# A change to a kernel

A Trainium2 kernel in Tile. Each change is traced through the code before it is run; then its result is given, and at the end why.

## The inputs

From the reference program:

~~~python
D_MODEL = 1024
BATCH = 1
SEQ = 256
DEPTH = 2
CTX_LEN = 256
GRID_W = 64
HEAD_DIM = 64
ROPE_THETA = 10000.0
EPS = 1e-6
Q_BLOCK = 128
N_BRANCH = 4
BRANCH_WIDTH = 256
A_HEADS = 4
A_KV_HEADS = 2
B_HEADS = 4
B_Q_RANK = 256
B_KV_RANK = 128
B_NOPE = 64
B_ROPE = 32
B_V = 64
C_HEADS = 4
C_KV_HEADS = 2
WINDOW = 128
WIN_BLOCK = 128
POOL_WINDOWS = (2, 4, 8, 16)
POOL_GROUPS = 4
POOL_DIM = 64
D_FF = ((8 * D_MODEL + 3 * 256 - 1) // (3 * 256)) * 256
IN_SPLITS = (A_HEADS * HEAD_DIM, A_KV_HEADS * HEAD_DIM, A_KV_HEADS * HEAD_DIM,
             B_Q_RANK, B_KV_RANK, B_ROPE,
             C_HEADS * HEAD_DIM, C_KV_HEADS * HEAD_DIM, C_KV_HEADS * HEAD_DIM,
             POOL_GROUPS * POOL_DIM, N_BRANCH * D_MODEL)
D_IN = sum(IN_SPLITS)
kernel_name = 'hybrid_prefix_diffusion_block'
_drawn_inputs = setup_inputs
def setup_inputs(seed: int = 0) -> dict:
    key = jax.random.key(seed)
    ks = iter(jax.random.split(key, 32))
    f32 = jnp.float32
    L = DEPTH
    def nrm(shape, fan_in):
        return jax.random.normal(next(ks), shape, f32) * fan_in ** -0.5
    def gain(shape, noise=0.02):
        return 1.0 + noise * jax.random.normal(next(ks), shape, f32)
    return {
        'x': jax.random.normal(next(ks), (BATCH, SEQ, D_MODEL), f32),
        'c': jax.random.normal(next(ks), (BATCH, D_MODEL), f32),
        'ctx': jax.random.normal(next(ks), (BATCH, CTX_LEN, D_MODEL), f32),
        'c_ctx': jax.random.normal(next(ks), (D_MODEL,), f32),
        'ada_w': nrm((L, D_MODEL, 6 * D_MODEL), D_MODEL),
        'ada_b': 0.02 * jax.random.normal(next(ks), (L, 6 * D_MODEL), f32),
        'mix_pre_g': gain((L, D_MODEL)),
        'mix_post_g': gain((L, D_MODEL)),
        'ffn_pre_g': gain((L, D_MODEL)),
        'ffn_post_g': gain((L, D_MODEL)),
        'w_in': nrm((L, D_MODEL, D_IN), D_MODEL),
        'a_qn_g': gain((L, HEAD_DIM)),
        'a_kn_g': gain((L, HEAD_DIM)),
        'b_qa_g': gain((L, B_Q_RANK)),
        'b_kva_g': gain((L, B_KV_RANK)),
        'b_w_qb': nrm((L, B_Q_RANK, B_HEADS * (B_NOPE + B_ROPE)), B_Q_RANK),
        'b_w_kvb': nrm((L, B_KV_RANK, B_HEADS * (B_NOPE + B_V)), B_KV_RANK),
        'c_sink': jax.random.normal(next(ks), (L, C_HEADS), f32),
        'd_w_pool': nrm((L, POOL_GROUPS, POOL_DIM, POOL_DIM), POOL_DIM),
        'd_scale': gain((L, POOL_GROUPS * POOL_DIM), 0.1),
        'w_branch': nrm((L, N_BRANCH, BRANCH_WIDTH, D_MODEL), BRANCH_WIDTH),
        'w_out': nrm((L, D_MODEL, D_MODEL), D_MODEL),
        'w_ffn1': nrm((L, D_MODEL, D_FF), D_MODEL),
        'w_ffn3': nrm((L, D_MODEL, D_FF), D_MODEL),
        'w_ffn2': nrm((L, D_FF, D_MODEL), D_FF),
    }
def setup_inputs(seed=0):
    import zlib
    import numpy as np
    out = dict(_drawn_inputs(seed))
    spreads = {}
    factors = {'mix_pre_g': 3.89,
     'mix_post_g': 3.946,
     'ffn_pre_g': 3.545,
     'ffn_post_g': 4.506,
     'a_qn_g': 8.0,
     'a_kn_g': 8.0,
     'b_qa_g': 8.0,
     'b_kva_g': 8.0,
     'c_sink': 8.0}
    for name, (base, spread) in spreads.items():
        noise = np.random.default_rng([zlib.crc32(name.encode()), seed]).standard_normal(out[name].shape)
        drawn = base * np.exp(spread * noise) if base else spread * noise
        out[name] = jnp.asarray(drawn.astype(out[name].dtype))
    for name, factor in factors.items():
        out[name] = (out[name] * factor).astype(out[name].dtype)
    return out
~~~

## The kernel

This version passes the check below. Parts that the changes do not touch are left out, as marked.

~~~python
from contextlib import ExitStack
import numpy as np
import concourse.bass as bass
import concourse.tile as tile
from concourse import mybir
F = mybir.dt.float32
R = mybir.dt.float32r
BF = mybir.dt.bfloat16
AF = mybir.ActivationFunctionType
ALU = mybir.AluOpType
AX = mybir.AxisListType
D = 1024
NK = 8
LAYERS = 2
D_FF = 2816
NF = D_FF // 128
# ... lines 17 to 22 stand in the diff
    row, col = (t // 64).astype(np.float32), (t % 64).astype(np.float32)
    def rope(rot):
        n = rot // 4
        inv = np.float32(10000.0) ** (-np.arange(n, dtype=np.float32) / np.float32(n))
        ang = np.concatenate([row[:, None] * inv, col[:, None] * inv], axis=-1).astype(np.float32)
        c, s = np.cos(ang).astype(np.float32), np.sin(ang).astype(np.float32)
        return np.concatenate([c, c, -s, s], axis=-1)
    def tok(a):
        return np.ascontiguousarray(a.reshape(2, 128, -1).transpose(1, 0, 2))
    r64, r32 = tok(rope(64)), tok(rope(32))
    pool = np.zeros((4, 256, 256), np.float32)
    for g, w in enumerate((2, 4, 8, 16)):
# ... lines 35 to 40 left out
    mask = np.zeros((128, 2, 128), np.float32)
    mask[:, 0][i[None, :] > i[:, None]] = NEG
    mask[:, 1][i[None, :] < i[:, None]] = NEG
    return {"rope64": r64, "rope32": r32, "pool": pool, "mask": mask, "ident": np.eye(128, dtype=np.float32)}
class Backbone:
    def __init__(self, tc, ctx, d):
        self.tc, self.nc, self.d = tc, tc.nc, d
        p = lambda name, bufs=1, **k: ctx.enter_context(tc.tile_pool(name=name, bufs=bufs, **k))
        self.const = p("const")
        self.wp = p("w")
        self.hp = p("h")
        self.mp = p("m")
        self.ap_ = p("ada")
        self.small = p("small", 5)
        self.psg = p("psg", 4, space=bass.MemoryType.PSUM)
        self.psa = p("psa", 4, space=bass.MemoryType.PSUM)
    def act(self, out, in_, func=AF.Copy, **k):
        return self.nc.scalar.activation(out, in_, func, **k)
    def tt(self, out, a, b, op):
        return self.nc.vector.tensor_tensor(out=out, in0=a, in1=b, op=op)
    def ts(self, out, a, s1, s2=None, op0=ALU.mult, op1=ALU.add):
        if s2 is None:
            return self.nc.vector.tensor_scalar(out=out, in0=a, scalar1=s1, scalar2=None, op0=op0)
        return self.nc.vector.tensor_scalar(out=out, in0=a, scalar1=s1, scalar2=s2, op0=op0, op1=op1)
    def stt(self, out, a, s, b, op0, op1):
        return self.nc.vector.scalar_tensor_tensor(out=out, in0=a, scalar=s, in1=b, op0=op0, op1=op1)
    def split(self, h, l, src, scale=None):
        if scale is None:
            self.act(h, src)
            self.tt(l, src, h.bitcast(F), ALU.subtract)
        else:
            self.act(h, src, scale=scale)
            self.stt(l, src, scale, h.bitcast(F), ALU.mult, ALU.subtract)
    def sm(self, n, tag):
        return self.small.tile([128, n], F, tag=tag, name=tag)
# ... lines 76 to 81 left out
    def wload(self, src, nk, n):
        raw = self.wp.tile([128, 1024], F, tag="raw", name="raw", bufs=3)
# ... lines 84 to 86 left out
        for k0 in range(0, nk, step):
            m = min(step, nk - k0)
            h = self.wp.tile([128, 512], R, tag="wh", name="wh", bufs=WB)
            l = self.wp.tile([128, 512], R, tag="wl", name="wl", bufs=WB)
            self.split(h[:, 0:m * n], l[:, 0:m * n], rv[:, k0:k0 + m].rearrange("p k n -> p (k n)"))
            out += [(h[:, i * n:(i + 1) * n], l[:, i * n:(i + 1) * n]) for i in range(m)]
        return out
    def wunit(self, w, c0, n, k0=0, nk=NK):
        v = w.rearrange("(k p) n -> p k n", p=128)
        out = []
        for k in range(k0, k0 + nk, 4):
            m = min(4, k0 + nk - k)
            out += self.wload(v[:, k:k + m, c0:c0 + n], m, n)
        return out
    def gemm(self, jobs, nk):
        for k in range(nk):
            for ps, lhs, rhs, opens in jobs:
                (ah, al), (bh, bl) = lhs[k], rhs[k]
                mm, last = self.nc.tensor.matmul, k == nk - 1
                mm(ps, ah, bh, start=k == 0 and opens, stop=False, skip_group_check=True)
                mm(ps, ah, bl, start=False, stop=False, skip_group_check=True)
                mm(ps, al, bh, start=False, stop=last, skip_group_check=True)
    def gemm1(self, ps, lhs, rhs):
        self.gemm([(ps, lhs, rhs, True)], len(lhs))
    def tr(self, out, in_):
        k = in_.shape[0]
        self.nc.tensor.transpose(out, in_, self.ident[0:k, 0:k])
    def pg(self):
        return self.psg.tile([128, 512], F, tag="g", name="g")
    def pa(self):
        return self.psa.tile([128, 512], F, tag="a", name="a")
    def setup(self):
        nc, d, c = self.nc, self.d, self.const
        t = lambda shape, name, dt=F: c.tile(shape, dt, name=name, tag=name)
        self.ident = t([128, 128], "ident")
        nc.sync.dma_start(self.ident, d["ident"])
# ... lines 123 to 129 stand in the diff
        self.mhalf = t([128, 8], "mhalf")
        nc.vector.memset(self.mhalf, -0.5)
        ps = self.pa()
        self.tr(ps[:, 0:16], cin)
        th, u = t([128, 16], "silu_t"), t([128, 16], "silu_u")
        self.cs = t([128, 2, 8], "cs")
        self.act(th, ps[:, 0:16], AF.Tanh, scale=0.5)
        self.stt(u, th, 1.0, ps[:, 0:16], ALU.add, ALU.mult)
        self.ts(self.cs.rearrange("p a b -> p (a b)"), u, 0.5)
    def setup2(self):
        nc, d, c = self.nc, self.d, self.const
        t = lambda shape, name, dt=F: c.tile(shape, dt, name=name, tag=name)
        g = nc.gpsimd.dma_start
        self.cols = []
        for l in range(LAYERS):
# ... lines 145 to 154 left out
            ps = self.pa()
            self.tr(ps[:, 0:85], vin)
            col = t([128, 85], f"cols{l}")
            self.act(col, ps[:, 0:85])
            self.cols.append(dict(mix=col[:, 0:8], ffn=col[:, 8:16], ada=col[:, 16:64], ds=col[:, 64:66],
# ... lines 160 to 165 left out
        self.mask, self.identb = t([128, 2, 128], "mask", BF), t([128, 128], "identb", BF)
        nc.vector.tensor_copy(self.mask, mf)
        nc.vector.tensor_copy(self.identb, self.ident)
    def layer_consts(self, l):
# ... lines 170 to 172 left out
        gk = t([128, 2, 64], "gk")
        g(gk[:, 0], d["a_qn_g"][l].partition_broadcast(128))
        g(gk[:, 1], d["a_kn_g"][l].partition_broadcast(128))
        self.gk = gk
        self.rg = t([128, 2, 2, 128], "rg")
        for tt in range(2):
            self.tt(self.rg[:, tt, :, 0:64], gk, self.r64[:, tt:tt + 1, 0:64].to_broadcast([128, 2, 64]), ALU.mult)
            for a, b in ((0, 32), (32, 0)):
                self.tt(self.rg[:, tt, :, 64 + a:96 + a], gk[:, :, b:b + 32],
                        self.r64[:, tt:tt + 1, 64 + a:96 + a].to_broadcast([128, 2, 32]), ALU.mult)
        self.sink, self.nsink = t([128, 4], "sink"), t([128, 4], "nsink")
        g(self.sink, d["c_sink"][l].partition_broadcast(128))
        self.ts(self.nsink, self.sink, -1.0)
        wpl = t([128, 2, 128], "wpl")
# ... lines 187 to 190 left out
        self.wpl = wpl
    def ada_first(self):
        w = self.d["ada_w"][0].rearrange("(k p) n -> p k n", p=128)
        ps = [self.pg() for _ in range(4)]
        for k in range(NK):
            for j in range(2):
                raw = self.wp.tile([128, 1024], F, tag="raw", name="raw", bufs=3)
                self.nc.sync.dma_start(raw, w[:, k, j * D:(j + 1) * D])
                for h in range(2):
                    self.nc.tensor.matmul(ps[2 * j + h][0:2], self.cs[:, :, k], raw[:, h * 512:(h + 1) * 512],
                                          start=k == 0, stop=k == NK - 1)
        out = []
        for j in range(2):
            pt = self.pa()
            v = pt[:, 0:16].rearrange("p (k s) -> p k s", s=2)
            for h in range(2):
                row = self.ap_.tile([128, 512], F, tag="acc", name="row", bufs=2)
                (self.act if h else self.nc.vector.tensor_copy)(row[0:2], ps[2 * j + h][0:2])
                for k in range(4):
                    self.tr(v[:, 4 * h + k], row[0:2, k * 128:(k + 1) * 128])
            out.append(v)
        return out
    def ada_cols(self, l, j, streams):
        out = {s: self.const.tile([128, NK], F, tag=f"ada{l}{j}{s}", name="adac") for s in streams}
        self.mod.update({(l, j, s): out[s] for s in streams})
        w = self.d["ada_w"][l].rearrange("(k p) n -> p k n", p=128)
# ... lines 217 to 243 stand in the diff
        sc = self.mod[l, o + 1, s]
        self.stt(sc, sc, 1.0, self.cols[l][which], ALU.add, ALU.mult)
        return sc, self.mod[l, o, s]
    def gate_rows(self, l, which, streams):
        out = {}
        j, post = {"mix": (2, "mixp"), "ffn": (5, "ffnp")}[which]
        for s in streams:
            g = out[s] = self.tp.tile([128, D], F, tag="G", name="G", bufs=2)
            col = self.mod[l, j, s]
            self.tt(col, col, self.cols[l][post], ALU.mult)
            parts = [self.small.tile([128, NK], dt, tag="gc" + n, name="gc" + n) for dt, n in ((R, "h"), (R, "l"))]
            self.split(parts[0], parts[1], col)
            for h in range(2):
                ps = self.pa()
                for i, p in enumerate(parts):
                    dg = self.wp.tile([128, 512], R, tag="wl" if i else "wh", name="dg", bufs=WB)
                    for k in range(4):
                        self.ts(dg[:, k * 128:(k + 1) * 128], self.ident, p[:, 4 * h + k:4 * h + k + 1].bitcast(F))
                    self.nc.tensor.matmul(ps, self.onesr, dg, start=i == 0, stop=i == 1)
                self.act(g[:, h * 512:h * 512 + 512], ps)
        return out
    def prenorm(self, s, xt, ab, h):
        a, b = ab
        xs = []
        for x in xt:
            ss, sq = self.sm(1, "ssn"), self.tp.tile([128, D], F, tag="sq", name="sq", bufs=1)
            self.act(sq, x, AF.Square, accum_out=ss)
            r = self.rstd(ss, 1, D, "n")
            y = self.tp.tile([128, D], F, tag="xs", name="xs", bufs=2)
            self.ts(y, x, r)
            xs.append(y)
        c = slice(s * 256, s * 256 + 256)
        for k in range(0, NK, 2):
            ps = self.pa()
            for i in range(2):
                for t in range(2):
                    self.tr(ps[:, i * 256 + t * 128:i * 256 + (t + 1) * 128], xs[t][:, (k + i) * 128:(k + i + 1) * 128])
            for i in range(2):
                t = self.tp.tile([128, 256], F, tag="hm", name="hm", bufs=2)
                self.act(t, ps[:, i * 256:(i + 1) * 256], AF.Identity, scale=a[:, k + i:k + i + 1], bias=b[:, k + i:k + i + 1])
                self.split(h[k + i][0][:, c], h[k + i][1][:, c], t)
    def h_tiles(self, name):
        return [tuple(self.hp.tile([128, 512], R, tag="h", name=name, bufs=16) for _ in range(2)) for _ in range(NK)]
    def cols_of(self, h, c):
        return [(a[:, c], b[:, c]) for a, b in h]
# ... lines 289 to 295 stand in the diff
            jobs = []
            for s in grp:
                ps = self.pg()
                for t in range(2):
                    out[s, t] = ps[:, 256 * t:256 * t + n]
                    jobs.append((out[s, t], self.cols_of(h, self.tok(s, t)), w, t == 0))
            self.gemm(jobs, nk)
# ... lines 303 to 329 stand in the diff
                sq = self.qp.tile([128, 6, 64], F, tag="zt", name="zsq", bufs=2)
                self.tt(sq[:, 0:n], zz, zz, ALU.mult)
                ss = self.sm(8, "ssq")
                self.nc.vector.reduce_sum(ss[:, 0:n], sq[:, 0:n], axis=AX.X)
                r = self.rstd(ss[:, 0:n], n, 64, "q")
                self.tt(zz, zz, r.unsqueeze(2).to_broadcast([128, n, 64]), ALU.mult)
                if s == 1:
                    for a, b, j in ((h0, 4, 0), (4, 6, 1)):
                        if b > a:
                            self.tt(z[:, a:b], z[:, a:b], self.gk[:, j:j + 1].to_broadcast([128, b - a, 64]), ALU.mult)
# ... lines 340 to 368 stand in the diff
        t2 = self.qp.tile([128, 6, 64], F, tag="zt", name="zt", bufs=2)
        for a, b, tab in parts:
            w = b - a
            bc = lambda x, m: x.to_broadcast([128, w, m])
            self.tt(t2[:, a:b, 0:h], z[:, a:b, h:n], bc(tab[:, :, n:n + h], h), ALU.mult)
            self.tt(t2[:, a:b, h:n], z[:, a:b, 0:h], bc(tab[:, :, n + h:2 * n], h), ALU.mult)
# ... lines 375 to 453 stand in the diff
        bw = self.group().rearrange("p a b -> p (a b)")
        wq = [bw[:, 768 * i:768 * i + 768].rearrange("p (k n) -> p k n", k=2) for i in range(2)]
        wk = [bw[:, 1536 + 512 * i:2048 + 512 * i] for i in range(2)]
        raw = self.wp.tile([128, 1024], F, tag="raw", name="raw", bufs=3)
        vq = raw[:, 0:768].rearrange("p (k n) -> p k n", k=2)
        nc.sync.dma_start(vq, self.d["b_w_qb"][l].rearrange("(k p) n -> p k n", p=128))
        for k in range(2):
            x = vq[:, k].rearrange("p (h e) -> p h e", h=4)
            for (a, b), (o, n) in (((0, 64), (0, 256)), ((64, 96), (256, 128))):
                y = [w[:, k, o:o + n].rearrange("p (h e) -> p h e", h=4) for w in wq]
                self.split(y[0], y[1], x[:, :, a:b])
        raw = self.wp.tile([128, 1024], F, tag="raw", name="raw", bufs=3)
        nc.sync.dma_start(raw[:, 0:512], self.d["b_w_kvb"][l])
        x = raw[:, 0:512].rearrange("p (h e) -> p h e", h=4)
        for i in range(2):
            y = [w[:, 256 * i:256 * i + 256].rearrange("p (h e) -> p h e", h=4) for w in wk]
            self.split(y[0], y[1], x[:, :, 64 * i:64 * i + 64])
        qT4 = self.group()
        kvT = self.qp.tile([128, 2, 512], R, tag="kvT", name="kvT")
        qT = [(qT4[:, 0], qT4[:, 1]), (qT4[:, 2], qT4[:, 3]), (kvT[:, 0], kvT[:, 1])]
        def latent(ps, n, s, t, slot):
            sq = self.qp.tile([128, 256], F, tag="zt", name="lsq", bufs=2)
            ss = self.sm(1, "ssl")
            self.act(sq[:, 0:n], ps[:, 0:n], AF.Square, accum_out=ss)
            r = self.rstd(ss, 1, n, "l")
            y = self.qp.tile([128, 256], F, tag="of", name="zl", bufs=2)
            self.act(y[:, 0:n], ps[:, 0:n], scale=r)
# ... lines 481 to 554 stand in the diff
                ps = self.pa()
                for e in range(2):
                    g = 2 * pair + e
                    for t in range(2):
                        nc.tensor.matmul(ps[64 * e:64 * e + 64, 0:256], u[s, t][:, g * 64:g * 64 + 64], bv[:, g, t],
                                         start=t == 0, stop=t == 1)
                pm = self.qp.tile([128, 256], F, tag="of", name="pm", bufs=2)
                self.act(pm, ps[:, 0:256])
                ps = self.pa()
                nc.tensor.matmul(ps[:, 0:256], self.wpl[:, pair], pm, start=True, stop=True)
                self.split(ot[0][:, pair, c], ot[1][:, pair, c], ps[:, 0:256], scale=self.cols[l]["ds"][:, pair:pair + 1])
    def gates(self, l, b, hs, streams, ot, m, first, mT):
        n = 256 * len(streams)
        ns = [(x[:, 0:n], y[:, 0:n]) for x, y in hs]
        on = [(ot[0][:, k, 0:n], ot[1][:, k, 0:n]) for k in range(2)]
        fs = lambda w, f: [(x[:, f * 128:f * 128 + 128], y[:, f * 128:f * 128 + 128]) for x, y in w]
        for cb in range(4):
# ... lines 572 to 577 stand in the diff
                self.act(th[f], pl[f][:, 0:n], AF.Tanh, scale=0.5)
            wb = self.wunit(self.d["w_branch"][l, b], cb * 256, 256, 0, 2)
            pp = [self.pg() for _ in range(2)]
            self.gemm([(pp[f][:, 0:n], fs(wb, f), on, True) for f in range(2)], 2)
            for f in range(2):
                ft = 2 * cb + f
                mm = m[ft]
                if first:
                    self.stt(mm, th[f], 1.0, pp[f][:, 0:n], ALU.add, ALU.mult)
                else:
                    self.stt(th[f], th[f], 1.0, pp[f][:, 0:n], ALU.add, ALU.mult)
# ... lines 589 to 594 stand in the diff
        r = self.rstd(ss, 1, D, "p")
        self.stt(y, y, r, g, ALU.mult, ALU.mult)
        self.tt(x, x, y, ALU.add)
    def mixer(self, l, xs, hs, streams):
        tc = self.tc
# ... lines 600 to 621 stand in the diff
            ab2 = {s: self.ab(l, "ffn", s) for s in streams}
            ys = {(s, t): self.tp.tile([128, D], F, tag="y", name="y", bufs=4) for s in streams for t in range(2)}
            ssp = {k: self.sm(4, "sspp") for k in ys}
            for cb in range(4):
                w = self.wunit(self.d["w_out"][l], cb * 256, 256)
                c = slice(cb * 256, cb * 256 + 256)
                order = [streams] if cb < 3 else [(s,) for s in streams]
                for k, ps in self.tok_gemm(mT, w, 256, order, NK).items():
                    sq = self.tp.tile([128, 256], F, tag="sq2", name="sq2", bufs=2)
                    self.act(ys[k][:, c], ps)
                    self.act(sq, ps, AF.Square, accum_out=ssp[k][:, cb:cb + 1])
            h2 = self.h_tiles("h2")
# ... lines 634 to 640 left out
    def load_x(self, s):
        src = self.d["ctx" if s else "x"][0]
        out = []
        for t in range(2):
            x = self.mp.tile([128, D], F, tag="m", name="x", bufs=4)
# ... lines 646 to 648 left out
    def ffn(self, l, xs, h2, streams, last):
# ... lines 650 to 665 left out
        for f0 in (0, half):
            G = []
            for fb in range(f0, f0 + half, 2):
                nf = min(2, f0 + half - fb)
                pss = []
# ... lines 671 to 707 left out
    def run(self):
        tc = self.tc
        self.setup()
        self.mod = {}
        first = self.ada_first()
        self.setup2()
        for j in range(2):
            for s in range(2):
                c = self.mod[0, j, s] = self.const.tile([128, NK], F, tag=f"ada0{j}{s}", name="adac")
                self.tt(c, first[j][:, :, s], self.cols[0]["ada"][:, j * NK:(j + 1) * NK], ALU.add)
        xs = {}
        for l in range(LAYERS):
            last = l == LAYERS - 1
            streams = (0,) if last else (0, 1)
            with ExitStack() as st:
                self.tp = st.enter_context(tc.tile_pool(name=f"pre{l}", bufs=1))
                self.layer_consts(l)
                hs = self.h_tiles("h1")
                for s in range(2):
                    if l == 0:
                        xs[s] = self.load_x(s)
                    self.prenorm(s, xs[s], self.ab(l, "mix", s), hs)
                if l == 0:
                    for j in range(2, 6):
                        for _ in self.ada_cols(0, j, (0, 1)):
                            pass
            h2 = self.mixer(l, xs, hs, streams)
            self.ffn(l, xs, h2, streams, last)
# ... lines 736 to 753 left out
~~~

## The check

Each version is built for the chip and then run in the instruction-level simulator with its race detector on. The run must end, and the outputs must be finite and agree with the reference within bounds. A version can fail by a data race, a semaphore race, a deadlock, NaN or inf, wrong values, a read of memory that it has not written, or a refusal by the build. The simulator fills memory that was never written with NaN and refuses most reads of bytes that still belong to an earlier tile. Tile gives a tile its slot at its first write; tiles of one tag take their slots in the order in which the code first writes them, while other ready work may be reordered; a deadlock over slots is found when the kernel is built.

## Change 1, to the kernel above

~~~diff
--- before.py
+++ after.py
@@ -17,6 +17,9 @@
 C_QA, C_KA, C_QBA, C_KVBA, C_QC, C_KC, C_U, C_G = 0, 256, 512, 768, 928, 1184, 1440, 1696
 EPS = 1e-6
 WB = 5
+GB = 4
+PB = 2
+FILL = (3.2, 1.8)
 NEG = -1e30
 def shape_tables():
     t = np.arange(256)
@@ -123,7 +126,7 @@
         cin = t([16, 128], "cin")
         nc.sync.dma_start(cin[0:8], d["c"].rearrange("o (k p) -> (o k) p", p=128))
         nc.sync.dma_start(cin[8:16], d["c_ctx"].rearrange("(k p) -> k p", p=128))
-        ones = t([128, 128], "ones")
+        ones = self.ones = t([128, 128], "ones")
         nc.vector.memset(ones, 1.0)
         self.onesr = t([128, 128], "onesr", R)
         self.act(self.onesr, ones)
@@ -217,27 +220,21 @@
         for h in range(2):
             c = slice(j * D + h * 512, j * D + h * 512 + 512)
             acc = {s: self.ap_.tile([128, 512], F, tag="acc", name="acc", bufs=2) for s in streams}
-            for k in range(0, NK, 2):
-                raw = self.ap_.tile([128, 2, 512], F, tag="araw", name="araw", bufs=2)
-                self.nc.gpsimd.dma_start(raw, w[:, k:k + 2, c])
-                for i in range(2):
-                    for s in streams:
-                        if k + i == 0:
-                            self.ts(acc[s], raw[:, i], self.cs[:, s, 0:1])
-                        else:
-                            self.stt(acc[s], raw[:, i], self.cs[:, s, k + i:k + i + 1], acc[s], ALU.mult, ALU.add)
+            for k in range(NK):
+                raw = self.ap_.tile([128, 512], F, tag="araw", name="araw", bufs=3)
+                self.nc.gpsimd.dma_start(raw, w[:, k, c])
+                for s in streams:
+                    if k == 0:
+                        self.ts(acc[s], raw, self.cs[:, s, 0:1])
+                    else:
+                        self.stt(acc[s], raw, self.cs[:, s, k:k + 1], acc[s], ALU.mult, ALU.add)
             for s in streams:
-                hh = self.wp.tile([128, 512], R, tag="wh", name="ah", bufs=WB)
-                ll = self.wp.tile([128, 512], R, tag="wl", name="al", bufs=WB)
-                self.split(hh, ll, acc[s])
                 ps = self.pa()
                 for k in range(4):
-                    for i, x in enumerate((hh, ll)):
-                        self.nc.tensor.matmul(ps[:, 2 * k:2 * k + 2], x[:, k * 128:(k + 1) * 128], self.onesr[:, 0:2],
-                                              start=i == 0, stop=i == 1)
-                v = ps[:, 0:8].rearrange("p (k e) -> p k e", e=2)[:, :, 0]
+                    self.nc.tensor.matmul(ps[:, k:k + 1], acc[s][:, k * 128:(k + 1) * 128], self.ones[:, 0:1],
+                                          start=True, stop=True)
                 o = j * NK + 4 * h
-                self.tt(out[s][:, 4 * h:4 * h + 4], v, self.cols[l]["ada"][:, o:o + 4], ALU.add)
+                self.tt(out[s][:, 4 * h:4 * h + 4], ps[:, 0:4], self.cols[l]["ada"][:, o:o + 4], ALU.add)
             yield
     def ab(self, l, which, s):
         o = {"mix": 0, "ffn": 3}[which]
@@ -289,7 +286,7 @@
     def tok(self, s, t):
         return slice(s * 256 + t * 128, s * 256 + t * 128 + 128)
     def group(self):
-        return self.qp.tile([128, 5, 512], R, tag="grp", name="grp", bufs=4)
+        return self.qp.tile([128, 5, 512], R, tag="grp", name="grp", bufs=GB)
     def tok_gemm(self, h, w, n, order, nk):
         out = {}
         for grp in order:
@@ -303,27 +300,23 @@
         return out
     def z_unit(self, l, c0, n, hs, streams):
         w = self.wunit(self.d["w_in"][l], c0, n)
-        for (s, t), ps in self.tok_gemm(hs, w, n, [streams], NK).items():
-            yield s, t, ps
+        return self.tok_gemm(hs, w, n, [streams], NK).items()
     def put_v(self, grps, s, t, ps):
         o = (2 * s + t) * 128
         for g, grp in enumerate(grps):
             v = grp[:, 4, o:o + 128]
             self.split(v[:, 0:64], v[:, 64:128], ps[:, g])
-    def qk_gqa(self, l, kind, cq, hs, ln):
-        streams = (0, 1)
-        zq = {}
-        for s, t, ps in self.z_unit(l, cq, 256, hs, streams if l < LAYERS - 1 else (0,)):
-            z = zq[s, t] = self.qp.tile([128, 6, 64], F, tag="zq", name="zq", bufs=5)
-            self.act(z[:, 0:4].rearrange("p a b -> p (a b)"), ps)
+    def z_gqa(self, l, kind, cq, hs, qs):
+        zq = {(s, t): self.qp.tile([128, 6, 64], F, tag="zq", name="zq", bufs=4) for s in (0, 1) for t in range(2)}
+        for (s, t), ps in self.z_unit(l, cq, 256, hs, qs):
+            self.act(zq[s, t][:, 0:4].rearrange("p a b -> p (a b)"), ps)
+        yield 5.2 * len(qs)
         grps = [self.group() for _ in range(2)]
-        for s, t, ps in self.z_unit(l, cq + 256, 256, hs, streams):
-            if (s, t) not in zq:
-                zq[s, t] = self.qp.tile([128, 6, 64], F, tag="zq", name="zq", bufs=5)
+        for (s, t), ps in self.z_unit(l, cq + 256, 256, hs, (0, 1)):
             z = zq[s, t]
             self.act(z[:, 4:6].rearrange("p a b -> p (a b)"), ps[:, 0:128])
             self.put_v(grps, s, t, ps[:, 128:256].rearrange("p (g d) -> p g d", g=2))
-            h0 = 0 if (l < LAYERS - 1 or s == 0) else 4
+            h0 = 0 if s in qs else 4
             zz = z[:, h0:6]
             n = 6 - h0
             if kind == "A":
@@ -340,29 +333,27 @@
             if s == 0:
                 parts = ((0, 4, self.rg[:, t, 0:1]), (4, 6, self.rg[:, t, 1:2])) if kind == "A" else ((0, 6, self.r64[:, t:t + 1]),)
                 self.rope(z, parts, 64)
-        for s in streams:
+        yield 10.4
+        self.zq, self.grps = zq, grps
+    def qk_gqa(self, qs):
+        zq, grps = self.zq, self.grps
+        pss = {}
+        for b in (2, 0, 1):
             ps = self.pa()
-            has_q = l < LAYERS - 1 or s == 0
-            blocks = ([0, 1] if has_q else []) + [2]
-            pss = {}
-            for b in blocks:
-                if b in (0, 2):
-                    ps = self.pa()
-                pss[b] = ps[:, 256 * (b % 2):256 * (b % 2) + 256]
+            for s in (qs if b < 2 else (0, 1)):
                 for t in range(2):
-                    self.tr(pss[b][:, t * 128:(t + 1) * 128], zq[s, t][:, 2 * b:2 * b + 2].rearrange("p a b -> p (a b)"))
-            c = slice(s * 256, s * 256 + 256)
-            for g in range(2):
-                grp = grps[g]
-                k = pss[2][64 * g:64 * g + 64]
-                for o in (0, 64):
-                    self.split(grp[o:o + 64, 2, c], grp[o:o + 64, 3, c], k)
-                if has_q:
-                    q0, q1 = pss[g][0:64], pss[g][64:128]
-                    self.act(grp[0:64, 0, c], q0)
-                    self.tt(grp[64:128, 0, c], q0, grp[0:64, 0, c].bitcast(F), ALU.subtract)
-                    self.act(grp[64:128, 1, c], q1)
-                    self.tt(grp[0:64, 1, c], q1, grp[64:128, 1, c].bitcast(F), ALU.subtract)
+                    self.tr(ps[:, self.tok(s, t)], zq[s, t][:, 2 * b:2 * b + 2].rearrange("p a b -> p (a b)"))
+            if b == 2:
+                for g in range(2):
+                    for o in (0, 64):
+                        self.split(grps[g][o:o + 64, 2], grps[g][o:o + 64, 3], ps[64 * g:64 * g + 64])
+            else:
+                n = 256 * len(qs)
+                grp, q0, q1 = grps[b], ps[0:64, 0:n], ps[64:128, 0:n]
+                self.act(grp[0:64, 0, 0:n], q0)
+                self.tt(grp[64:128, 0, 0:n], q0, grp[0:64, 0, 0:n].bitcast(F), ALU.subtract)
+                self.act(grp[64:128, 1, 0:n], q1)
+                self.tt(grp[0:64, 1, 0:n], q1, grp[64:128, 1, 0:n].bitcast(F), ALU.subtract)
         return grps
     def rope(self, z, parts, n):
         h = n // 2
@@ -375,79 +366,97 @@
             self.tt(z[:, a:b, 0:n], z[:, a:b, 0:n], bc(tab[:, :, 0:n], n), ALU.mult)
         a, b = parts[0][0], parts[-1][1]
         self.tt(z[:, a:b, 0:n], z[:, a:b, 0:n], t2[:, a:b, 0:n], ALU.add)
-    def scores_gqa(self, ps, grp, a, qc, kc):
-        q, r = grp[:, a], slice(64 * a, 64 * a + 64)
+    def scores(self, kind, grp, a, qc, kc):
+        if kind == "B":
+            q = lambda i: grp[0:96, i, qc]
+            k = lambda i: grp[0:96, 2 + i, kc]
+            return [(q(0), k(0)), (q(0), k(1)), (q(1), k(0))]
+        r = slice(64 * a, 64 * a + 64)
         return [(grp[:, a, qc], grp[:, 2, kc]), (grp[r, a, qc], grp[r, 3, kc])]
-    def scores_mla(self, ps, grp, a, qc, kc):
-        q = lambda i: grp[0:96, i, qc]
-        k = lambda i: grp[0:96, 2 + i, kc]
-        return [(q(0), k(0)), (q(0), k(1)), (q(1), k(0))]
-    def attend(self, kind, grp, a, head, s, scale):
+    def soft(self, kind, grp, a, head, s, qt):
         nc = self.nc
-        kts = [2, 3] if s else [0, 1, 2, 3]
+        scale = 96 ** -0.5 if kind == "B" else 0.125
         kc = slice(256, 512) if s else slice(0, 512)
-        nk = 128 * len(kts)
-        pth = self.qp.tile([128, 4, 256], R, tag="pth", name="pth", bufs=2)
-        ptl = self.qp.tile([128, 4, 256], R, tag="ptl", name="ptl", bufs=2)
-        for qt in range(2):
+        nk = kc.stop - kc.start
+        ps = self.pa()
+        mms = self.scores(kind, grp, a, self.tok(s, qt), kc)
+        masked = kind == "C" and s == 0
+        for i, (x, y) in enumerate(mms):
+            nc.tensor.matmul(ps[:, 0:nk], x, y, start=i == 0, stop=i == len(mms) - 1 and not masked)
+        if masked:
+            m0 = 128 - 128 * qt
+            nc.tensor.matmul(ps[:, m0:m0 + 128], self.identb, self.mask[:, qt], start=False, stop=True)
+        nm = self.sm(1, "nm")
+        nc.vector.reduce_max(nm, ps[:, 0:nk], axis=AX.X)
+        if kind == "C":
+            self.ts(nm, nm, -scale, self.nsink[:, head:head + 1], ALU.mult, ALU.min)
+        else:
+            self.ts(nm, nm, -scale)
+        p = self.qp.tile([128, 512], F, tag="p", name="p", bufs=PB)[:, 0:nk]
+        sm = self.sm(1, "sume")
+        self.act(p, ps[:, 0:nk], AF.Exp, scale=scale, bias=nm, accum_out=sm)
+        if kind == "C":
+            e = self.sm(1, "esink")
+            self.act(e, self.sink[:, head:head + 1], AF.Exp, bias=nm)
+            self.tt(sm, sm, e, ALU.add)
+        ri = self.sm(1, "rinv")
+        nc.vector.reciprocal(ri, sm)
+        self.ts(p, p, ri)
+        return p
+    def attend(self, kind, heads, ot, streams):
+        nc = self.nc
+        units = [(i, s, qt) for s in streams for i in range(len(heads)) for qt in range(2)]
+        f = {}
+        def turn(u, p):
+            i, s, qt = u
+            nkt = p.shape[1] // 128
+            if qt == 0:
+                self.pt = [self.qp.tile([128, 4, 256], R, tag=n, name=n, bufs=2) for n in ("pth", "ptl")]
             ps = self.pa()
-            o = s * 256 + qt * 128
-            qc = slice(o, o + 128)
-            mms = (self.scores_mla if kind == "B" else self.scores_gqa)(ps, grp, a, qc, kc)
-            masked = kind == "C" and s == 0
-            for i, (x, y) in enumerate(mms):
-                nc.tensor.matmul(ps[:, 0:nk], x, y, start=i == 0, stop=i == len(mms) - 1 and not masked)
-            if masked:
-                m0 = 128 - 128 * qt
-                nc.tensor.matmul(ps[:, m0:m0 + 128], self.identb, self.mask[:, qt], start=False, stop=True)
-            nm = self.sm(1, "nm")
-            nc.vector.reduce_max(nm, ps[:, 0:nk], axis=AX.X)
-            if kind == "C":
-                self.ts(nm, nm, -scale, self.nsink[:, head:head + 1], ALU.mult, ALU.min)
-            else:
-                self.ts(nm, nm, -scale)
-            p = self.qp.tile([128, 512], F, tag="p", name="p", bufs=2)
-            sm = self.sm(1, "sume")
-            self.act(p[:, 0:nk], ps[:, 0:nk], AF.Exp, scale=scale, bias=nm, accum_out=sm)
-            if kind == "C":
-                e = self.sm(1, "esink")
-                self.act(e, self.sink[:, head:head + 1], AF.Exp, bias=nm)
-                self.tt(sm, sm, e, ALU.add)
-            ri = self.sm(1, "rinv")
-            nc.vector.reciprocal(ri, sm)
-            self.ts(p[:, 0:nk], p[:, 0:nk], ri)
-            pt = self.pa()
-            for i in range(len(kts)):
-                self.tr(pt[:, i * 128:(i + 1) * 128], p[:, i * 128:(i + 1) * 128])
-            v = pt[:, 0:nk].rearrange("p (k q) -> p k q", q=128)
+            for k in range(nkt):
+                self.tr(ps[:, k * 128:(k + 1) * 128], p[:, k * 128:(k + 1) * 128])
             w = slice(qt * 128, qt * 128 + 128)
-            self.split(pth[:, 0:len(kts), w], ptl[:, 0:len(kts), w], v)
-        po = self.pa()
-        n = len(kts)
-        for j, pt in enumerate((pth, ptl)):
-            for i, kt in enumerate(kts):
-                nc.tensor.matmul(po[:, 0:256], grp[:, 4, kt * 128:kt * 128 + 128], pt[:, i], start=j == 0 and i == 0,
-                                 stop=j == 1 and i == n - 1)
-        return po
-    def branch_heads(self, kind, heads, ot, streams, scale):
-        for pair in range(len(heads) // 2):
-            for s in streams:
-                f = self.qp.tile([128, 256], F, tag="of", name="of", bufs=2)
-                for e in range(2):
-                    grp, a, head = heads[2 * pair + e]
-                    po = self.attend(kind, grp, a, head, s, scale)
-                    r = slice(64 * e, 64 * e + 64)
-                    self.act(f[r], po[64:128, 0:256])
-                    self.tt(f[r], po[0:64, 0:256], f[r], ALU.add)
+            self.split(self.pt[0][:, 0:nkt, w], self.pt[1][:, 0:nkt, w], ps[:, 0:nkt * 128].rearrange("p (k q) -> p k q", q=128))
+            return self.pt
+        def values(u, pt):
+            i, s, qt = u
+            grp, a, head = heads[i]
+            kts = (2, 3) if s else (0, 1, 2, 3)
+            po = self.pa()
+            n = len(kts)
+            for j in range(2):
+                for k in range(n):
+                    nc.tensor.matmul(po[:, 0:256], grp[:, 4, kts[k] * 128:kts[k] * 128 + 128], pt[j][:, k],
+                                     start=j == 0 and k == 0, stop=j == 1 and k == n - 1)
+            e = head % 2
+            if e == 0:
+                f[s] = self.qp.tile([128, 256], F, tag="of", name="of", bufs=2)
+            r = slice(64 * e, 64 * e + 64)
+            self.act(f[s][r], po[64:128, 0:256])
+            self.tt(f[s][r], po[0:64, 0:256], f[s][r], ALU.add)
+            if e == 1:
                 c = slice(s * 256, s * 256 + 256)
-                ch = heads[2 * pair][2] // 2
-                self.split(ot[0][:, ch, c], ot[1][:, ch, c], f)
+                self.split(ot[0][:, head // 2, c], ot[1][:, head // 2, c], f[s])
+        ps = {}
+        late = None
+        for j in range(len(units) + 1):
+            if j < len(units):
+                i, s, qt = units[j]
+                grp, a, head = heads[i]
+                ps[j] = self.soft(kind, grp, a, head, s, qt)
+            if late:
+                values(*late)
+                late = None
+            if j:
+                u = units[j - 1]
+                pt = turn(u, ps.pop(j - 1))
+                if u[2] == 1:
+                    late = (u, pt)
+                yield FILL[u[1]]
+        values(*late)
     def o_tiles(self):
         return [self.qp.tile([128, 2, 512], R, tag="o", name="o", bufs=4) for _ in range(2)]
-    def branch_gqa(self, l, kind, cq, hs, streams, ot):
-        grps = self.qk_gqa(l, kind, cq, hs, None)
-        self.branch_heads(kind, [(grps[h // 2], h % 2, h) for h in range(4)], ot, streams, 0.125)
-    def branch_mla(self, l, hs, streams, ot):
+    def z_mla(self, l, hs, qs):
         nc = self.nc
         both = (0, 1)
         cols = self.cols[l]
@@ -481,74 +490,71 @@
             pt = self.pa()
             for k in range(n // 128):
                 self.tr(pt[:, k * 128:(k + 1) * 128], y[:, k * 128:(k + 1) * 128])
-            c = slice(s * 256 + t * 128, s * 256 + t * 128 + 128)
+            c = self.tok(s, t)
             for k in range(n // 128):
                 g = cols["qa"][:, k:k + 1] if n == 256 else cols["kva"]
                 self.split(qT[slot + k][0][:, c], qT[slot + k][1][:, c], pt[:, k * 128:(k + 1) * 128], scale=g)
-        for s, t, ps in self.z_unit(l, C_QBA, 256, hs, streams):
+        for (s, t), ps in self.z_unit(l, C_QBA, 256, hs, qs):
             latent(ps, 256, s, t, 0)
         zr = {}
-        for s, t, ps in self.z_unit(l, C_KVBA, 160, hs, both):
+        for (s, t), ps in self.z_unit(l, C_KVBA, 160, hs, both):
             latent(ps, 128, s, t, 2)
             z = zr[s, t] = self.qp.tile([128, 5, 32], F, tag="zr", name="zr", bufs=4)
             self.act(z[:, 4], ps[:, 128:160])
         lat = lambda slot, c: (qT[slot][0][:, c], qT[slot][1][:, c])
         for s in both:
             for t in range(2):
-                c = slice(s * 256 + t * 128, s * 256 + t * 128 + 128)
                 z = zr[s, t]
-                if s in streams:
+                if s in qs:
                     ps = self.pg()
-                    self.gemm1(ps[:, 0:128], [lat(k, c) for k in range(2)], [(wq[0][:, k, 256:384], wq[1][:, k, 256:384]) for k in range(2)])
+                    self.gemm1(ps[:, 0:128], [lat(k, self.tok(s, t)) for k in range(2)],
+                               [(wq[0][:, k, 256:384], wq[1][:, k, 256:384]) for k in range(2)])
                     self.act(z[:, 0:4].rearrange("p a b -> p (a b)"), ps[:, 0:128])
                 if s == 0:
                     self.rope(z, ((0, 5, self.r32[:, t:t + 1]),), 32)
-        heads = []
-        ptr = {}
-        for s in both:
-            pt = self.pa()
+        self.mla = wq, wk, lat, zr
+    def qk_mla(self, pair, qs):
+        wq, wk, lat, zr = self.mla
+        grps = [self.group() for _ in range(2)]
+        m = slice(pair * 128, pair * 128 + 128)
+        n = 256 * len(qs)
+        pq, pk = self.pa(), self.pa()
+        self.gemm1(pq[:, 0:n], [(wq[0][:, k, m], wq[1][:, k, m]) for k in range(2)], [lat(k, slice(0, n)) for k in range(2)])
+        for e in range(2):
+            self.split(grps[e][0:64, 0, 0:n], grps[e][0:64, 1, 0:n], pq[64 * e:64 * e + 64, 0:n])
+        self.gemm1(pk, [(wk[0][:, m], wk[1][:, m])], [lat(2, slice(0, 512))])
+        for e in range(2):
+            self.split(grps[e][0:64, 2], grps[e][0:64, 3], pk[64 * e:64 * e + 64])
+        pq, pk = self.pa(), self.pa()
+        for s in (0, 1):
             for t in range(2):
-                if s in streams:
-                    self.tr(pt[:, t * 128:t * 128 + 128], zr[s, t][:, 0:4].rearrange("p a b -> p (a b)"))
-                self.tr(pt[0:32, 256 + t * 128:256 + t * 128 + 128], zr[s, t][:, 4])
-            ptr[s] = pt
-        for pair in range(2):
-            grps = [self.group() for _ in range(2)]
-            m = slice(pair * 128, pair * 128 + 128)
-            for s in both:
-                c = slice(s * 256, s * 256 + 256)
-                if s in streams:
-                    ps = self.pg()
-                    self.gemm1(ps[:, 0:256], [(wq[0][:, k, m], wq[1][:, k, m]) for k in range(2)], [lat(k, c) for k in range(2)])
-                    for e in range(2):
-                        g, hd = grps[e], 2 * pair + e
-                        self.split(g[0:64, 0, c], g[0:64, 1, c], ps[64 * e:64 * e + 64, 0:256])
-                        rq = ptr[s][32 * hd:32 * hd + 32, 0:256]
-                        self.split(g[64:96, 0, c], g[64:96, 1, c], rq)
-                ps = self.pg()
-                self.gemm1(ps[:, 0:256], [(wk[0][:, m], wk[1][:, m])], [lat(2, c)])
-                for e in range(2):
-                    g = grps[e]
-                    self.split(g[0:64, 2, c], g[0:64, 3, c], ps[64 * e:64 * e + 64, 0:256])
-                    rk = ptr[s][0:32, 256:512]
-                    self.split(g[64:96, 2, c], g[64:96, 3, c], rk)
-                for t in range(2):
-                    ct = slice(s * 256 + t * 128, s * 256 + t * 128 + 128)
-                    ps = self.pg()
-                    vm = slice(256 + pair * 128, 256 + pair * 128 + 128)
-                    self.gemm1(ps[:, 0:128], [lat(2, ct)], [(wk[0][:, vm], wk[1][:, vm])])
-                    self.put_v(grps, s, t, ps[:, 0:128].rearrange("p (g d) -> p g d", g=2))
-            heads += [(grps[e], 0, 2 * pair + e) for e in range(2)]
-            self.branch_heads("B", heads[-2:], ot, streams, 96 ** -0.5)
-    def branch_pool(self, l, hs, streams, ot):
+                if s in qs:
+                    self.tr(pq[0:64, self.tok(s, t)], zr[s, t][:, 2 * pair:2 * pair + 2].rearrange("p a b -> p (a b)"))
+                self.tr(pk[0:32, self.tok(s, t)], zr[s, t][:, 4])
+        for e in range(2):
+            g = grps[e]
+            self.split(g[64:96, 0, 0:n], g[64:96, 1, 0:n], pq[32 * e:32 * e + 32, 0:n])
+            self.split(g[64:96, 2], g[64:96, 3], pk[0:32])
+        vm = slice(256 + pair * 128, 256 + pair * 128 + 128)
+        ps = self.pa()
+        for s in (0, 1):
+            for t in range(2):
+                c = self.tok(s, t)
+                self.gemm([(ps[:, c], [lat(2, c)], [(wk[0][:, vm], wk[1][:, vm])], s + t == 0)], 1)
+                self.put_v(grps, s, t, ps[:, c].rearrange("p (g d) -> p g d", g=2))
+        return [(grps[e], 0, 2 * pair + e) for e in range(2)]
+    def z_pool(self, l, hs, streams):
+        band = self.qp.tile([128, 5, 512], F, tag="grp", name="band", bufs=GB)
+        bv = band.rearrange("p a b -> p (a b)")[:, 0:2048].rearrange("p (g t n) -> p g t n", g=4, t=2)
+        self.nc.gpsimd.dma_start(bv, self.d["pool"])
+        u = {}
+        for (s, t), ps in self.z_unit(l, C_U, 256, hs, streams):
+            u[s, t] = self.qp.tile([128, 256], F, tag="zq", name="u", bufs=4)
+            self.act(u[s, t], ps)
+        self.u = u, bv
+    def pool(self, l, streams, ot):
         nc = self.nc
-        band = self.qp.tile([128, 5, 512], F, tag="grp", name="band", bufs=4)
-        bv = band.rearrange("p a b -> p (a b)")[:, 0:2048].rearrange("p (g t n) -> p g t n", g=4, t=2)
-        nc.gpsimd.dma_start(bv, self.d["pool"])
-        u = {}
-        for s, t, ps in self.z_unit(l, C_U, 256, hs, streams):
-            u[s, t] = self.qp.tile([128, 256], F, tag="zq", name="u", bufs=5)
-            self.act(u[s, t], ps)
+        u, bv = self.u
         for s in streams:
             c = slice(s * 256, s * 256 + 256)
             for pair in range(2):
@@ -572,6 +578,7 @@
             wg = self.wunit(self.d["w_in"][l], C_G + b * D + cb * 256, 256)
             pl = [self.pg() for _ in range(2)]
             self.gemm([(pl[f][:, 0:n], fs(wg, f), ns, True) for f in range(2)], NK)
+            yield 5.2 * len(streams)
             th = []
             for f in range(2):
                 th.append(self.qp.tile([128, 512], F, tag="th", name="th", bufs=3)[:, 0:n])
@@ -589,6 +596,7 @@
                     self.tt(mm, mm, th[f], ALU.add)
                     if mT is not None:
                         self.split(mT[ft][0][:, 0:n], mT[ft][1][:, 0:n], mm, scale=0.5)
+            yield 1.3 * len(streams)
     def postnorm(self, y, ssp, nss, x, g):
         ss = self.sm(1, "ssp")
         self.nc.vector.reduce_sum(ss, ssp[:, 0:nss], axis=AX.X)
@@ -600,22 +608,54 @@
         with ExitStack() as st:
             self.qp = self.tp = st.enter_context(tc.tile_pool(name=f"mix{l}", bufs=1))
             ots = {}
-            ots["D"] = self.o_tiles()
-            self.branch_pool(l, hs, streams, ots["D"])
-            ots["A"] = self.o_tiles()
-            self.branch_gqa(l, "A", C_QA, hs, streams, ots["A"])
             n = 256 * len(streams)
-            m = [self.mp.tile([128, D], F, tag="m", name="m", bufs=4) for _ in range(NK * n // D)]
-            m = [m[f * n // D][:, f * n % D:f * n % D + n] for f in range(NK)]
+            m, mT = [], []
+            def fill():
+                for j, (b, name) in enumerate(((3, "D"), (0, "A"), (1, "B"), (2, "C"))):
+                    while name not in done:
+                        yield None
+                    if not m:
+                        t = [self.mp.tile([128, D], F, tag="m", name="m", bufs=4) for _ in range(NK * n // D)]
+                        m.extend(t[f * n // D][:, f * n % D:f * n % D + n] for f in range(NK))
+                    if j == 3:
+                        mT.extend(self.h_tiles("mT"))
+                    yield from self.gates(l, b, hs, streams, ots[name], m, j == 0, mT if j == 3 else None)
+            done, gen, left = set(), fill(), [0.0]
+            def run(main):
+                for t in main:
+                    left[0] += t
+                    while left[0] > 0:
+                        c = next(gen)
+                        if c is None:
+                            break
+                        left[0] -= c
+            def drain(g):
+                for _ in g:
+                    pass
+            def heads(grps, hs_):
+                return [(grps[h // 2], h % 2, h) for h in hs_]
+            for x in "DA":
+                ots[x] = self.o_tiles()
+            self.z_pool(l, hs, streams)
+            drain(self.z_gqa(l, "A", C_QA, hs, streams))
+            ga = self.qk_gqa(streams)
+            self.pool(l, streams, ots["D"])
+            done.add("D")
+            self.z_mla(l, hs, streams)
+            run(self.attend("A", heads(ga, range(4)), ots["A"], streams))
+            done.add("A")
+            b0 = self.qk_mla(0, streams)
             ots["B"] = self.o_tiles()
-            self.branch_mla(l, hs, streams, ots["B"])
+            run(self.attend("B", b0, ots["B"], streams))
+            b1 = self.qk_mla(1, streams)
+            drain(self.z_gqa(l, "C", C_QC, hs, streams))
+            run(self.attend("B", b1, ots["B"], streams))
+            done.add("B")
+            gc = self.qk_gqa(streams)
             ots["C"] = self.o_tiles()
-            self.branch_gqa(l, "C", C_QC, hs, streams, ots["C"])
-            self.gates(l, 3, hs, streams, ots["D"], m, True, None)
-            self.gates(l, 0, hs, streams, ots["A"], m, False, None)
-            self.gates(l, 1, hs, streams, ots["B"], m, False, None)
-            mT = self.h_tiles("mT")
-            self.gates(l, 2, hs, streams, ots["C"], m, False, mT)
+            run(self.attend("C", heads(gc, range(4)), ots["C"], streams))
+            done.add("C")
+            drain(gen)
         with ExitStack() as st:
             self.tp = st.enter_context(tc.tile_pool(name=f"out{l}", bufs=1))
             g1 = self.gate_rows(l, "mix", streams)
~~~

### Trace

1. Inventory, in diff order.
   - Constants `GB = 4`, `PB = 2`, `FILL`.
   - `self.ones` keeps the F ones tile.
   - `ada_cols`: `araw` becomes [128,512] with 3 bufs; F matmuls of one column go into a psa bank.
   - `group()` takes `GB`; `z_unit` returns items.
   - `z_gqa`/`qk_gqa` split the old function; tag `zq` goes from 5 bufs to 4; one psa bank per block.
   - `soft`/`turn`/`values` pipeline attention over tags `p`, `pth`, `ptl`, `of`, `a`.
   - `z_mla`/`qk_mla` are split, with psa in place of psg for most products.
   - `z_pool`/`pool` are split, with `u` under tag `zq`, 4 bufs.
   - `gates` becomes a generator.
   - `mixer` issues the parts in a new order.

2. `ada_cols`. `acc[s]` is F, `self.ones[:, 0:1]` is F, and `ones` is memset in `setup`. Output columns k=0..3 of one bank each get `start=True, stop=True`. By the Trainium skill's PSUM page a start clears bits and not data, so a later start leaves earlier finished columns intact. `ps[:, 0:4]` is then fully written. The `araw` slots total 3*2 KiB against 2*4 KiB before, so they shrink. Closed.

3. Tag `grp`, 4 slots. First writes in order: band, A0, A1, bw, qT4, b0 pair, b1 pair, C pair. Band is last read in `pool`, written before `z_mla`, so qT4 can take its slot. The A pair ends with `attend("A")`, and the b0 pair takes those. The b1 pair takes b0's. bw and qT4 are last read in `qk_mla(1)`, and the C pair takes them. Slots come from those that are free, so a strict rotation is not needed; the former order, which had pair 1 written while bw and qT4 were live, needed the same. This tag closes if band is really released by then, which depends on `pool` running.

4. `qk_gqa` values. Layer 0: b=2 transposes four 128-column blocks into 512 columns; k splits read `ps[64*g:64*g+64]` whole. b=0,1 read `ps[...,0:512]`, all written. Layer 1: qs=(0,), n=256, only columns 0..255 are written and read; for s=1 only heads 4:6 of `zq` are written, and only block 2 is transposed. Closed.

5. `qk_mla`. `pq[0:64]` receives the 64 rows of two heads; rows `32*e:32*e+32` go to partitions 64:96 of the group. `pk[0:32]` is written for all four blocks. The v product opens the bank once (`s + t == 0`), and the later blocks use disjoint columns whose bits are clear, so they overwrite. Closed.

6. Attention pipeline. Unit 0: `soft`, j=0. j=1: `soft(1)`, then `turn(0)` creates `pth`/`ptl`. j=2: `soft(2)`, `turn(1)` with qt=1 sets `late`. j=3: `values`, then `turn(2)` switches to unit 2, qt=0, and takes a second pair. `p` has at most two live: `soft(j)` before `turn(j-1)`. `of` has one per stream, closed at odd heads. The last `late` is flushed by the final `values(*late)`. `p.shape[1] // 128` gives 4 or 2. Closed.

7. The fill generator. While a name is not in `done` it yields None and `run` breaks, so `next(gen)` cannot be exhausted before "C" is added; `drain(gen)` ends it. `mT` takes `h` slots while later `cb` trips still read `hs`; the blocked splits feed nothing in `gates`, so those trips' gemms can go ahead. Closed.

8. Tag `zq`. `z_pool` writes `u[s, t] = self.qp.tile([128, 256], F, tag="zq", name="u", bufs=4)`. Layer 0 has streams (0,1): four `u` tiles, hence all four slots. Their only readers are in `pool`: the matmuls with `u[s, t][:, g * 64:g * 64 + 64]`. After `z_pool`, the mixer runs `drain(self.z_gqa(l, "A", ...))`, which makes four more tiles of tag `zq` in the same pool `self.qp`. The first write, `self.act(zq[s, t][:, 0:4]...)`, needs a slot that only the release of a `u` gives. `self.pool(...)` is called after both `z_gqa` and `qk_gqa`. Question: can the pool's reads be brought forward by the scheduler, since other ready work may be reordered?

9. What the pool reads need. They go into `ps = self.pa()`, tag `a` of `psa`, the first of them in each bank as the tile's first write. `qk_gqa(streams)` stands before it and makes three tiles of that same tag, in the loop `for b in (2, 0, 1): ps = self.pa()`. Their first writes are `self.tr(ps[...], zq[s, t][:, 2 * b:2 * b + 2]...)`, reading the A tiles. Tiles of one tag are first written in code order, so the pool's first bank cannot be written before those three. Having four psa slots does not help, for the order and not the count binds.

10. The cycle for layer 0: the first A `zq` write waits for a `u` slot; `u` waits for the pool matmuls; the first pool matmul waits for the b=2, b=0 and b=1 banks; those wait for the transposes of A's `zq`. Nothing in it is timing dependent. The former order ran the whole pool branch before branch A, so every `u` reader stood ahead of the first A `zq` write, and 5 bufs sufficed.

11. Layer 1, same test: streams (0,) gives two `u`, the q unit takes the other two slots, and the s=1 tiles' first write in the k/v unit again needs a `u` slot. The cycle recurs, though layer 0 already stops the build.

12. Weighing. The operands, PSUM groups, `grp` lifetimes and pipeline close. The `zq` sharing between `u` and branch A, with `pool` placed after `qk_gqa`, leaves four holders and four claimants on four slots, with the holders' readers locked behind the claimants by tag `a`. Forecast: the build finds a slot deadlock before any value is computed.

Verdict before the run: it deadlocks (chance of passing: 5 in 100).

### Result

The version deadlocked.

~~~text
DeadlockException: Deadlock detected!
Tile wpl_9502 (needed by I-9503, InstMemset from kernel.py::190) is waiting for a slot of tag 'wpl' (without tag= or offset=, a tile's tag is its name) of pool 'const' (bufs=1); all of that tag's slots are held by wpl_253.
Tile gk_9488 (needed by I-9489, InstDMACopy from kernel.py::177) is waiting for a slot of tag 'gk' (without tag= or offset=, a tile's tag is its name) of pool 'const' (bufs=1); all of that tag's slots are held by gk_239.
Tile sink_9498 (needed by I-9500, InstDMACopy from kernel.py::187) is waiting for a slot of tag 'sink' (without tag= or offset=, a tile's tag is its name) of pool 'const' (bufs=1); all of that tag's slots are held by sink_249.
Tile zq_937 (needed by I-1059, InstActivation from kernel.py::61) is waiting for a slot of tag 'zq' (without tag= or offset=, a tile's tag is its name) of pool 'mix0' (bufs=4); all of that tag's slots are held by u_929, u_931, u_933, u_935.
Tile g_1373 (needed by I-1375, InstMatmult from kernel.py::109) is waiting for a slot of tag 'g' (without tag= or offset=, a tile's tag is its name) of pool 'psg' (bufs=4); all of that tag's slots are held by g_1085, g_1086, g_961, g_962.
Tile raw_1545 (needed by I-1546, InstDMACopy from kernel.py::88) is waiting for a slot of tag 'raw' (without tag= or offset=, a tile's tag is its name) of pool 'w' (bufs=3); all of that tag's slots are held by raw_1335, raw_1345, raw_1535.
Tile wh_1541 (needed by I-1543, InstActivation from kernel.py::61) is waiting for a slot of tag 'wh' (without tag= or offset=, a tile's tag is its name) of pool 'w' (bufs=5); all of that tag's slots are held by wh_1355, wh_1359, wh_1365, wh_1369, wh_1537.
Tile acc_6272 (needed by I-6276, InstTensorScalarPtr from kernel.py::66) is waiting for a slot of tag 'acc' (without tag= or offset=, a tile's tag is its name) of pool 'ada' (bufs=2); all of that tag's slots are held by acc_6002, acc_6003.
[cut]
~~~

## Trying a fix

Steps 8 to 10 found this. The message's zq_937, pool 'mix0', bufs=4, is the first A tile of `z_gqa`; holders u_929, u_931, u_933 and u_935 are the four `u` tiles. Moving `self.pool` before `z_gqa` puts their readers ahead without enlarging SBUF use.

~~~diff
--- before.py
+++ after.py
@@ -638,7 +638,7 @@
                 ots[x] = self.o_tiles()
             self.z_pool(l, hs, streams)
+            self.pool(l, streams, ots["D"])
             drain(self.z_gqa(l, "A", C_QA, hs, streams))
             ga = self.qk_gqa(streams)
-            self.pool(l, streams, ots["D"])
             done.add("D")
             self.z_mla(l, hs, streams)
~~~

The pool's banks of tag `a` now precede the A transposes, so every `u` can be released before A claims `zq`, in both layers. No tile is added. The remaining risk is a hidden cycle among `o`, `grp` and `g`: by the `FILL` sums the gates of D finish during the first B attention, before the blocked C projection, so that chain closes. A fault in left-out lines could still show. Chance of passing: 85 in 100.

The patched version passed the check.

The run confirms that the moved call alone removes the deadlock and that no second fault stops the check; the patched version was not run on a chip. It does not test the `FILL` sums of the forecast. Those sums place the end of D's gates in the first B attention for layer 0 only; in layer 1 eight units of 3.2 make 25.6, and the last part of D's gates is issued once the sum passes 24.7, still within A's attention. The patch cures the fault and gives up only the late place of `pool` behind branch A's projection and transposes. A separate tag with four slots for `u` would be another place to mend, at more SBUF, and was not run.

## Why change 1 failed

The deciding rule, given with the check, is that tiles of one tag are first written in code order. The printed part of the message does not show the link through tag `a`; it follows from the code. The other waits it prints were likely consequences, since moving the one call removed them all.

The old kernel ran the whole pool branch before branch A, and that order, not its fifth slot, protected these lines.

On a chip. The build stops while the instructions are being ordered, so no program exists and nothing reaches a chip.

The trace in hindsight. The forecast was right, and steps 8 to 10 decided it. The message confirms the `zq` half by name.

Step 3 left the `grp` order open with "if band is really released by then"; in the patched version `pool` runs earlier and the check passes, so that doubt is settled there. Step 11 is false as argued. In layer 1 the s=1 tiles do wait for a `u` slot, but the first write of each of the three banks reads `zq[0, 0]`, which has a slot. The b=0 and b=1 banks need no s=1 tile at all, and the waiting b=2 bank holds only one of the four slots of tag `a`. The pool's banks can therefore follow and release `u`, so the printed lines give no such cycle in layer 1. The run does not test this, since the build stopped on `mix0`.

The trace never tested tag `o`, whose four slots D and A fill before B and C claim them. The patched version leaves those lines as they were and passes, so that tag does not block in this order.

To carry over. When producers and consumers of one branch are split and another branch's tiles share its tag, compare the slot count with the tiles still unread. Then check whether their readers need a tile of another tag that is ordered behind the new claimants.
